# A change to a kernel

A Trainium2 kernel in Tile. Each change is traced through the code before it is run; then its result is given, and at the end why.

## The inputs

From the reference program:

~~~python
D_MODEL = 1024
BATCH = 1
SEQ = 512
DEPTH = 2
F_WIDTH = D_MODEL
F_GROUP_DIM = 128
F_GROUPS = F_WIDTH // F_GROUP_DIM
RET_HEADS = 4
RET_DK = D_MODEL // RET_HEADS
RET_DV = D_MODEL // RET_HEADS
RET_QK = RET_HEADS * RET_DK
RET_V = RET_HEADS * RET_DV
CHUNK = 128
ROPE_BASE = 10000.0
DECAY_OFFSET_FWD = 0.0
DECAY_OFFSET_BWD = 0.5
D_FF = 2816
CONV_WIDTH = 3
N_MOD = 6
EPS = 1e-6
IN_SIZES = (F_WIDTH, RET_QK, RET_QK, RET_V, RET_V, D_MODEL, D_MODEL)
D_IN = F_WIDTH + 2 * RET_QK + 2 * RET_V + 2 * D_MODEL
DEPTH_2 = 1
CTX_LEN = 256
GRID_W = 64
N_MOD_2 = 9
M_HEADS = 4
M_HD = 128
M_W = M_HEADS * M_HD
CONV_W = 3
POOL_WINDOWS = (2, 4, 8, 16)
POOL_GROUPS = len(POOL_WINDOWS)
POOL_W = 512
POOL_GW = POOL_W // POOL_GROUPS
MIX_W = M_W + POOL_W
M_COLS = 3 * M_W + 4 * M_HEADS
IN_COLS = M_COLS + POOL_W
_drawn_inputs = setup_inputs
def setup_inputs(seed=0):
    out = dict(first_inputs(seed))
    for name, value in second_inputs(seed + 1).items():
        if name != "x":
            out[name + "_2"] = value
    return out
def setup_inputs(seed=0):
    import zlib
    import numpy as np
    out = dict(_drawn_inputs(seed))
    spreads = {}
    factors = {'norm1_g': 6.387,
     'norm2_g': 5.009,
     'conv_b': 5.343,
     'conv_b_2': 3.691,
     'i_bias_2': 8.0,
     'head_norm_2': 4.978}
    for name, (base, spread) in spreads.items():
        noise = np.random.default_rng([zlib.crc32(name.encode()), seed]).standard_normal(out[name].shape)
        drawn = base * np.exp(spread * noise) if base else spread * noise
        out[name] = __import__('jax').numpy.asarray(drawn.astype(out[name].dtype))
    for name, factor in factors.items():
        out[name] = (out[name] * factor).astype(out[name].dtype)
    return out
~~~

## The kernel

This version passes the check below. Parts that the changes do not touch are left out, as marked.

~~~python
import math
from contextlib import ExitStack
import numpy as np
import concourse.bass as bass
import concourse.tile as tile
from concourse import mybir
from concourse._compat import with_exitstack
from concourse.masks import make_identity
F32 = mybir.dt.float32
F32R = mybir.dt.float32r
BF16 = mybir.dt.bfloat16
I32 = mybir.dt.int32
AF = mybir.ActivationFunctionType
ALU = mybir.AluOpType
PSUM = bass.MemoryType.PSUM
P = 128
D = 1024
KD = D // P
S = 512
DEPTH = 2
DFF = 2816
NPAIR = DFF // P
HEADS = 4
CTX = 256
T2 = CTX + S
EPS = 1e-6
GROUPS1 = [(0, 5), (5, 10), (10, 16), (16, 22)]
GROUPS2 = [(0, 4), (4, 8), (8, 12), (12, 16), (16, 22)]
GROUPS3 = [(0, 6), (6, 12), (12, 18), (18, 22)]
HALVES = [(0, 256), (256, 512)]
RGUESS = 1596981248.0
RA, RB, RC, RD = -3.957985960161154, 4.58417016965793, -0.8428823065236795, 1.486394837158597
LEAD = 0.3741598747514828
WMAX = 1056
COLS = [
# ... lines 36 to 40 left out
COFF = {}
# ... lines 42 to 45 left out
NCOLS = _o
@with_exitstack
def tile_two_blocks(ctx: ExitStack, tc: tile.TileContext, I, out):
    nc = tc.nc
    pe, act, dve, pool_e, sp = nc.tensor, nc.scalar, nc.vector, nc.gpsimd, nc.sync
    cst = ctx.enter_context(tc.tile_pool(name="cst", bufs=1))
    xp = ctx.enter_context(tc.tile_pool(name="xp", bufs=1))
    wp = ctx.enter_context(tc.tile_pool(name="wp", bufs=4))
    hp = ctx.enter_context(tc.tile_pool(name="hp", bufs=8))
    tp = ctx.enter_context(tc.tile_pool(name="tp", bufs=6))
    crs = ExitStack()
    crp = crs.enter_context(tc.tile_pool(name="crp", bufs=1, side="right"))
    pp = ctx.enter_context(tc.tile_pool(name="pp", bufs=6, space=PSUM))
    sp_ = ctx.enter_context(tc.tile_pool(name="spp", bufs=2, space=PSUM))
    uid = [0]
    def nm(s):
        uid[0] += 1
        return f"{s}_{uid[0]}"
    def T(n=S, tag="t", pool=None, dt=F32, p=P, bufs=None):
        t = (pool or tp).tile([p, n], dt, tag=tag, name=nm(tag), bufs=bufs)
        return t
    def PS(n=S, tag="mm"):
        pool = pp if tag == "mm" else sp_
        return pool.tile([P, 512], F32, tag=tag, name=nm(tag))[:, :n]
    def f(ap):
        return ap.bitcast(F32)
    ident = cst.tile([P, P], F32, name="ident")
    make_identity(nc, ident)
    identL = cst.tile([P, P], F32, name="identL")
    dve.tensor_scalar(identL, ident, LEAD, None, op0=ALU.mult)
    meanc = cst.tile([P, 3], F32, name="meanc")
# ... lines 77 to 79 left out
    zero = cst.tile([1, P], BF16, name="zero")
    dve.memset(zero, 0.0)
    def col(name, i):
        o = COFF[name] + i
        return cols[:, o:o + 1]
    bgq = []
    bgr = [0.0, 0.0]
    def wload(src, n, p=P, eng=None):
        raw = wp.tile([P, WMAX], F32, tag="raw", name=nm("raw"), bufs=4)
        sp.dma_start(raw[:p, :n], src)
        w = wsplit(raw[:p, :n], n, p, eng)
        bgr[0] += bgr[1]
        while bgr[0] >= 1.0:
            bgr[0] -= 1.0
            if bgq:
                bgq.pop(0)()
        return w
    def wsplit(raw, n, p=P, eng=None):
        hi = wp.tile([P, WMAX], F32R, tag="whi", name=nm("whi"))
        lo = wp.tile([P, WMAX], F32R, tag="wlo", name=nm("wlo"))
        act.activation(hi[:p, :n], raw, AF.Copy)
        (eng or dve).tensor_tensor(lo[:p, :n], raw, f(hi[:p, :n]), op=ALU.subtract)
        return hi[:p, :n], lo[:p, :n]
    def whold(src, n, slots):
        raw = wp.tile([P, WMAX], F32, tag="raw", name=nm("raw"), bufs=4)
        sp.dma_start(raw[:, :n], src)
        hi, lo = slots()
        act.activation(hi, raw[:, :n], AF.Copy)
        dve.tensor_tensor(lo, raw[:, :n], f(hi), op=ALU.subtract)
        return hi, lo
    def wk(w, k, width=P):
        return w[0][:, k * width:(k + 1) * width], w[1][:, k * width:(k + 1) * width]
    def split(src, hi, lo, eng=None):
        act.activation(hi, src, AF.Copy)
        (eng or dve).tensor_tensor(lo, src, f(hi), op=ALU.subtract)
    def mm(outs, ws, first=True, last=True):
        n = len(ws)
        for k, (wh, wl) in enumerate(ws):
            for ps, r in outs:
                pe.matmul(ps, lhsT=wh, rhs=r[k][0], start=first and k == 0, stop=False)
                pe.matmul(ps, lhsT=wh, rhs=r[k][1], start=False, stop=False)
            for ps, r in outs:
                pe.matmul(ps, lhsT=wl, rhs=r[k][0], start=False, stop=last and k == n - 1)
    def rsqrt_small(m, n, tag="sy"):
# ... lines 124 to 139 left out
        return y
    def mean_sq(parts, n):
        nt = n // P
        pm = PS(nt, "sm")
        pe.matmul(pm, lhsT=zero, rhs=zero[:, 0:nt], start=True, stop=False)
        for i, (sq, mc) in enumerate(parts):
            for t in range(nt):
                pe.matmul(pm[:, t:t + 1], lhsT=sq[:, t * P:(t + 1) * P], rhs=meanc[:, mc:mc + 1],
                          start=False, stop=i == len(parts) - 1 and t == nt - 1)
        return pm
    def bcast(y, n):
        pr = PS(n, "sm")
        for t in range(n // P):
            pe.matmul(pr[:, t * P:(t + 1) * P], lhsT=y[:, t:t + 1].to_broadcast([P, P]), rhs=identL,
                      start=True, stop=True)
        return pr
    def rstd_bcast(parts, n):
        return bcast(rsqrt_small(mean_sq(parts, n), n // P), n)
    def sumsq(tiles, n, scale=None, tail=2, na=1):
        both = T() if scale else T(S, "acc", bufs=1)
        parts = [both[:, i * n:(i + 1) * n] for i in range(na)]
# ... lines 161 to 177 left out
    def cut(tiles, c):
        return [t[:, c[0]:c[1]] for t in tiles]
    def hslots(n, tags=("hh", "hl"), pool=None):
        return [((pool or hp).tile([P, n], F32R, tag=tags[0], name=nm(tags[0]), bufs=8),
                 (pool or hp).tile([P, n], F32R, tag=tags[1], name=nm(tags[1]), bufs=8)) for _ in range(KD)]
    def scale_shift(tiles, R, G, SH, h, c):
        n = c[1] - c[0]
        for k, t in enumerate(tiles):
            hi, lo = h[k][0][:, c[0]:c[1]], h[k][1][:, c[0]:c[1]]
            tt = T()[:, :n]
            dve.scalar_tensor_tensor(tt, t, G(k), R, op0=ALU.mult, op1=ALU.mult)
            act.activation(hi, tt, AF.Identity, bias=SH(k))
            dve.scalar_tensor_tensor(lo, tt, SH(k), f(hi), op0=ALU.add, op1=ALU.subtract)
    def norm_part(tiles, c, G, SH, h, tail=1):
        xs = cut(tiles, c)
        R = rstd_bcast(sumsq(xs, c[1] - c[0], tail=tail), c[1] - c[0])
        scale_shift(xs, R, G, SH, h, c)
    def silu_row(src, pool):
        b = pool.tile([P, D], F32, tag="crow", name=nm("crow"))
        sg = wp.tile([P, WMAX], F32, tag="raw", name=nm("csig"), bufs=4)[:, :D]
        sp.dma_start(b, src.to_broadcast([P, D]))
        act.activation(sg, b, AF.Sigmoid)
        dve.tensor_tensor(b, b, sg, op=ALU.mult)
        return b
    def modcols(src, dsts, idx, raws=None):
        for n_, i in enumerate(idx):
            if raws:
                raw = raws[n_]
            else:
                raw = wp.tile([P, WMAX], F32, tag="raw", name=nm("ada"), bufs=4)
                sp.dma_start(raw[:, :D], src[i])
            for vec, dst, lim in dsts:
                if i >= lim:
                    continue
                junk = T(D, dt=BF16)
                dve.scalar_tensor_tensor(junk, raw[:, :D], 1.0, vec, op0=ALU.mult, op1=ALU.mult,
                                         accum_out=dst[:, i:i + 1])
    def drain_bg(rate):
        while bgq:
            bgq.pop(0)()
        bgr[1] = rate
    def mcols(r, c):
        return [(hi[:, c[0]:c[1]], lo[:, c[0]:c[1]]) for hi, lo in r]
    def mtiles(srcs, rhs, parts, ws=None):
        ws = ws or [wload(s_, D) for s_ in srcs]
        pss = [PS() for _ in srcs]
        for c in parts:
            for w, ps in zip(ws, pss):
                mm([(ps[:, c[0]:c[1]], mcols(rhs, c))], [wk(w, k) for k in range(KD)])
        return pss
    def head_ws(up, nh):
        return {(j, half): wload(up[half * NPAIR + j], D, eng=pool_e) for j in range(nh) for half in (0, 1)}
    def ffn(segs, up, down, groups, act_fn, sink, fp, bufs, heads, tails, hold=True,
            ws=None, start=None, before_tail=None):
        order = []
        for j in range(NPAIR):
            order.append(("p", 0, j))
            for gi, (a, b) in enumerate(groups[:-1]):
                if min(b + 2, NPAIR) - 1 == j:
                    order.append(("d", gi, 0))
        hid = {}
        nh, hparts = heads
        first = {}
        ws = ws or head_ws(up, nh)
        ws = {jh: [wk(w, k) for k in range(KD)] for jh, w in ws.items()}
        xs_ = ExitStack()
        xw = None
        for j, half in [(j, half) for j in range(nh) for half in (0, 1)]:
            if (j, half) not in ws:
                xw = xw or xs_.enter_context(tc.tile_pool(name=nm("dw"), bufs=1, side="right"))
                raw = wp.tile([P, WMAX], F32, tag="raw", name=nm("raw"), bufs=4)
                sp.dma_start(raw[:, :D], up[half * NPAIR + j])
                ws[j, half] = []
                for i in (0, 1):
                    hl = [xw.tile([P, S], F32R, name=nm("dw")) for _ in (0, 1)]
                    split(raw[:, i * S:(i + 1) * S], *hl, eng=pool_e)
                    ws[j, half] += [wk(hl, k) for k in range(4)]
        for si, c in hparts:
            for j in range(nh):
                for half in (0, 1):
                    if (j, half, si) not in first:
                        first[j, half, si] = PS(segs[si][0])
                    mm([(first[j, half, si][:, c[0]:c[1]], mcols(segs[si][1], c))],
                       ws[j, half])
        xs_.close()
        if start:
            start()
        for kind, gi, j in order:
            if kind == "p":
                if j < nh:
                    pss = [[first[j, half, si] for si in range(len(segs))] for half in (0, 1)]
                else:
                    pss = [[PS(n) for n, _ in segs] for _ in (0, 1)]
                    for half in (0, 1):
                        w = wload(up[half * NPAIR + j], D)
                        mm([(pss[half][si], h) for si, (n, h) in enumerate(segs)],
                           [wk(w, k) for k in range(KD)])
                hid[j] = []
                for si, (n, h) in enumerate(segs):
                    hi = fp.tile([P, n], F32R, tag=f"dh{si}", name=nm("dh"), bufs=bufs)
                    lo = fp.tile([P, n], F32R, tag=f"dl{si}", name=nm("dl"), bufs=bufs)
                    v = act_fn(pss[0][si], pss[1][si], j, n)
                    split(v, hi, lo)
                    hid[j].append((hi, lo))
            else:
                a, b = groups[gi]
                for m in range(KD):
                    w = wload(down[m][:, a * P:b * P], (b - a) * P)
                    outs = [(PS(n), [hid[j][si] for j in range(a, b)]) for si, (n, h) in enumerate(segs)]
                    mm(outs, [wk(w, k) for k in range(b - a)])
                    for si, (n, h) in enumerate(segs):
                        sink(si, m, outs[si][0], (0, n), gi == 0)
        a, b = groups[-1]
        nb = (b - a) * P
        held = []
        hs_ = ExitStack()
        if hold:
            tw = hs_.enter_context(tc.tile_pool(name=nm("tw"), bufs=8))
            held = [whold(down[m][:, a * P:b * P], nb,
                          lambda: [tw.tile([P, nb], F32R, tag=t_, name=nm(t_)) for t_ in ("twh", "twl")])
                    for m in range(KD)]
        if before_tail:
            before_tail()
        for si, c, after in tails:
            for m in range(KD):
                w = held[m] if hold else wload(down[m][:, a * P:b * P], nb, eng=pool_e if si else dve)
                ps = PS(c[1] - c[0])
                mm([(ps, mcols([hid[j][si] for j in range(a, b)], c))], [wk(w, k) for k in range(b - a)])
                sink(si, m, ps, c, False)
            after(c)
        hs_.close()
    crow = silu_row(I["c"], crp)
    x = [xp.tile([P, S], F32, tag=f"x{k}", name=f"x{k}") for k in range(KD)]
    for k in range(KD):
        sp.dma_start(x[k], I["xT"][:, k * S:(k + 1) * S])
    sts = ExitStack()
    stp = sts.enter_context(tc.tile_pool(name="stp", bufs=6, side="right"))
    def ada_load(i):
        t = stp.tile([P, D], F32, tag="ada", name=nm("ada"))
        sp.dma_start(t, I["adaT"][0][i])
        return t
    ada = {i: ada_load(i) for i in (8, 0)}
    cols = cst.tile([P, NCOLS], F32, name="cols")
    sp.dma_start(cols, I["cols"])
    mods = []
    for l in range(DEPTH):
        raw = cst.tile([P, 48], F32, name=f"modr{l}")
        mod = cst.tile([P, 48], F32, name=f"mod{l}")
        g1 = cst.tile([P, 16], F32, name=f"gm{l}")
        mods.append((raw, mod, g1))
    def mod1(l, idx, raws=None):
        modcols(I["adaT"][l], [(crow, mods[l][0], 48)], idx, raws)
    def fin1(l, a, b):
        raw, mod, gm = mods[l]
        o = COFF["adab"] + l * 48
        dve.tensor_tensor(mod[:, a:b], raw[:, a:b], cols[:, o + a:o + b], op=ALU.add)
        for c0, gname, dst in ((8, "n1g", 0), (32, "n2g", 8)):
            if a <= c0 < b:
                go = COFF[gname] + l * 8
                dve.scalar_tensor_tensor(gm[:, dst:dst + 8], mod[:, c0:c0 + 8], 1.0,
                                         cols[:, go:go + 8], op0=ALU.add, op1=ALU.mult)
    def token_mix(l, h, after, before_tail, ws, mo, mp):
        raw, mod, gm = mods[l]
        win = I["winT"][l]
        yr = []
        with tc.tile_pool(name=f"ret{l}", bufs=1) as rp:
            cosT = rp.tile([P, S], F32, name=nm("cosT"))
            sinT = rp.tile([P, S], F32, name=nm("sinT"))
            sp.dma_start(cosT, I["rope_c"])
            sp.dma_start(sinT, I["rope_s"])
            def qk_of(hd):
                srcs = [win[8 + 2 * hd], win[9 + 2 * hd], win[16 + 2 * hd], win[17 + 2 * hd]]
                if hd == 0 and l == 0:
                    return hq["qk0"]
                if hd == 0:
                    return mtiles(srcs, h, HALVES, ws)
                return mtiles(srcs[:2], h, [(0, S)]) + mtiles(srcs[2:], h, [(0, S)])
            def yr_slot():
                return [mp.tile([P, S], F32R, tag=t_, name=nm(t_), bufs=8) for t_ in ("yrh", "yrl")]
            pend = []
            def rot(pss, nme):
                r = []
                for e in (0, 1):
                    m1, m2 = T(), T()
                    dve.tensor_tensor(m1, pss[0], cosT if e == 0 else sinT, op=ALU.mult)
                    dve.tensor_tensor(m2, pss[1], sinT if e == 0 else cosT, op=ALU.mult)
                    dve.tensor_tensor(m1, m1, m2, op=ALU.subtract if e == 0 else ALU.add)
                    hi = rp.tile([P, S], F32R, tag=f"{nme}h{e}", name=nm(nme))
                    lo = rp.tile([P, S], F32R, tag=f"{nme}l{e}", name=nm(nme))
                    split(m1, hi, lo)
                    r.append((hi, lo))
                return r
            def qk_rot(hd, qq=None):
                qk = qq + mtiles([win[16 + 2 * hd], win[17 + 2 * hd]], h, [(0, S)]) if qq else qk_of(hd)
                return rot(qk[:2], "q"), rot(qk[2:], "k")
            q, kk = qk_rot(0)
            for hd in range(HEADS):
                dm = rp.tile([P, 896], F32, tag="dm", name=nm("dm"))
# ... lines 376 to 378 left out
                for lt in range(4):
# ... lines 380 to 390 left out
                    hi = rp.tile([P, 256], F32R, tag="vh", name=nm("vh"), bufs=4)
                    lo = rp.tile([P, 256], F32R, tag="vl", name=nm("vl"), bufs=4)
# ... lines 393 to 398 left out
                def scores(lt):
                    ps = PS()
                    mm([(ps, q)], [(kk[e][0][:, lt * P:(lt + 1) * P], kk[e][1][:, lt * P:(lt + 1) * P])
                                   for e in (0, 1)])
                    t = T()
                    dve.tensor_tensor(t, ps, dm[:, 384 - P * lt:896 - P * lt], op=ALU.mult)
                    hi = rp.tile([P, S], F32R, tag="ph", name=nm("ph"), bufs=3)
                    lo = rp.tile([P, S], F32R, tag="pl", name=nm("pl"), bufs=3)
                    split(t, hi, lo)
                    return hi, lo
                def values(lt, pr):
                    for e in (0, 1):
                        mm([(py[e], [pr])], [(vt[lt][0][:, e * P:(e + 1) * P], vt[lt][1][:, e * P:(e + 1) * P])],
                           first=lt == 0, last=lt == 3)
                sg, prs = [], []
                for e in (0, 1):
# ... lines 415 to 421 left out
                    s_ = rp.tile([P, S], F32, tag=f"sg{e}", name=nm("sg"))
# ... lines 423 to 435 left out
                acc = rp.tile([P, S], F32, tag="acc", name=nm("acc"))
# ... lines 437 to 448 left out
                def norm_head(acc=acc, yg=yg):
                    R = rstd_bcast([(acc, 1)], S)
                    for e in (0, 1):
                        hi, lo = yr_slot()
                        dve.tensor_tensor(yg[e], yg[e], R, op=ALU.mult)
                        split(yg[e], hi, lo)
                        yr.append((hi, lo))
# ... lines 456 to 458 left out
        pq = mo.enter_context(tc.tile_pool(name=f"pq{l}", bufs=1))
        with tc.tile_pool(name=f"fou{l}", bufs=1) as fp:
            gt_ = fp.tile([P, 317], F32, name=nm("dftg"))
            sp.dma_start(gt_, I["dft_g"])
            tabs = []
            for n_ in ("dft_c", "dft_s"):
                raw = wp.tile([P, WMAX], F32, tag="raw", name=nm("raw"), bufs=4)
                sp.dma_start(raw[:, :516], I[n_])
                hi = fp.tile([P, 516], F32R, name=nm("tbh"))
                lo = fp.tile([P, 516], F32R, name=nm("tbl"))
                split(raw[:, :516], hi, lo)
                tabs.append((hi, lo))
            asp = [[fp.tile([P, 8, 2], F32R, name=nm("asp")) for _ in (0, 1)] for st in (0, 1)]
            first_s = fp.tile([P, 8, 2], F32, name=nm("firsts"))
            def seq(outs, src, tab):
                mm([(outs, [(tab[0][:, st * 258:(st + 1) * 258], tab[1][:, st * 258:(st + 1) * 258])
                            for st in (0, 1)])], src)
            def split_bias(ps, bias, p):
                hi = pq.tile([P, 258], F32R, name=nm("pqh"))
                lo = pq.tile([P, 258], F32R, name=nm("pql"))
                if bias is None:
                    split(ps, hi[:p], lo[:p])
                else:
                    act.activation(hi[:p], ps, AF.Identity, bias=bias)
                    dve.scalar_tensor_tensor(lo[:p], ps, bias, f(hi[:p]), op0=ALU.add, op1=ALU.subtract)
                return hi[:p], lo[:p]
            for half in (0, 1):
                uc = fp.tile([P, 4, 258], F32, tag="uc", name=nm("uc"))
                Ue, Uo = [], []
                for g in range(4):
# ... lines 489 to 492 left out
                    ue = fp.tile([P, 256], F32, tag="ue", name=nm("ue"), bufs=5)
                    uo = fp.tile([P, 256], F32, tag="uo", name=nm("uo"), bufs=5)
# ... lines 495 to 499 left out
                for st in (0, 1):
# ... lines 501 to 507 left out
                    for dst, c0 in ((Ac, 0), (As, 65)):
                        hi = fp.tile([P, 4, 63], F32R, tag="ah", name=nm("ah"), bufs=4)
                        lo = fp.tile([P, 4, 63], F32R, tag="al", name=nm("al"), bufs=4)
# ... lines 511 to 517 left out
                first = fp.tile([P, 2], F32, tag="first", name=nm("first"), bufs=2)
# ... lines 519 to 529 left out
            first = fp.tile([P, 2], F32, tag="first", name=nm("first"), bufs=2)
# ... lines 531 to 534 left out
        with tc.tile_pool(name=f"mrg{l}", bufs=1) as gp:
            mg = []
            for m in range(8):
                rw = wp.tile([P, WMAX], F32, tag="raw", name=nm("rwf"), bufs=4)
# ... lines 539 to 543 left out
                wfs = gp.tile([16, P], F32, tag="wfs", name=nm("wfs"), bufs=1)
                sp.dma_start(wfs, I["wfS"][l, m])
                wfsh = gp.tile([16, P], F32R, tag="wfsh", name=nm("wfsh"), bufs=1)
                wfsl = gp.tile([16, P], F32R, tag="wfsl", name=nm("wfsl"), bufs=1)
# ... lines 548 to 572 left out
                hi = gp.tile([P, S], F32R, name=nm("mgh"))
                lo = gp.tile([P, S], F32R, name=nm("mgl"))
                split(sa, hi, lo)
                mg.append((hi, lo))
            def out_part(m, w, k0, c):
                ps = PS(c[1] - c[0])
                mm([(ps, mcols(mg[k0:k0 + 4], c))], [wk(w, k) for k in range(4)])
                dve.scalar_tensor_tensor(x[m][:, c[0]:c[1]], ps, mod[:, 16 + m:17 + m],
                                         x[m][:, c[0]:c[1]], op0=ALU.mult, op1=ALU.add)
            for m in range(8):
                out_part(m, wload(I["woutT"][l, m][:, 0:512], 512), 0, (0, S))
            held = [whold(I["woutT"][l, m][:, 512:1024], 512,
                          lambda: [mp.tile([P, S], F32R, tag=t_, name=nm(t_), bufs=8) for t_ in ("yrh", "yrl")])
                    for m in range(8)]
            before_tail()
            for c in HALVES:
                for m in range(8):
                    out_part(m, held[m], 4, c)
                after(c)
        mo.close()
    def conv(ps, wname, bname, wi, bi, n, taps):
        t = T()[:, :n]
        act.activation(t, ps, AF.Identity, bias=col(bname, bi), scale=col(wname, taps[1] + wi))
        dve.scalar_tensor_tensor(t[:, 1:n], ps[:, 0:n - 1], col(wname, taps[0] + wi), t[:, 1:n],
                                 op0=ALU.mult, op1=ALU.add)
        dve.scalar_tensor_tensor(t[:, 0:n - 1], ps[:, 1:n], col(wname, taps[2] + wi), t[:, 0:n - 1],
                                 op0=ALU.mult, op1=ALU.add)
        return t
    c2rows = []
    m2r = cst.tile([P, 2, 72], F32, name="m2r")
    m2 = cst.tile([P, 2, 72], F32, name="m2")
    G2 = cst.tile([P, 2, 24], F32, name="G2")
    Z2 = cst.tile([P, 2, 24], F32, name="Z2")
    def mod2(i):
        if not c2rows:
            c2rows.append(silu_row(I["c2"], crp))
        if i < 40 and len(c2rows) < 2:
            c2rows.append(silu_row(I["cc"], hq["pool"]))
        modcols(I["wmodT"], [(c2rows[0], m2r[:, 0, :], 72)] + ([(c2rows[1], m2r[:, 1, :], 40)] if i < 40 else []), [i])
    hq = {}
    def n1(l):
        raw, mod, gm = mods[l]
        hq["h"] = hslots(S)
        return lambda c: norm_part(x, c, lambda k: gm[:, k:k + 1], lambda k: mod[:, k:k + 1], hq["h"])
    def n2(l):
        raw, mod, gm = mods[l]
        hq["h"] = hslots(S)
        return lambda c: norm_part(x, c, lambda k: gm[:, 8 + k:9 + k], lambda k: mod[:, 24 + k:25 + k], hq["h"])
# ... lines 621 to 637 left out
    fgG = cst.tile([P, 8], F32, name="fgG")
    later = []
    def between(c):
        n = c[1] - c[0]
        nt = n // P
# ... lines 643 to 647 left out
        xs = cut(x, c)
# ... lines 649 to 656 left out
        r1 = rsqrt_small(p1s, nt, "r1_")
        scale_shift(xs, R12, lambda k: fgG[:, k:k + 1], lambda k: m2[:, 0, k:k + 1], hq["h"], c)
        later.append((xs, r1, n))
    def start0(mp):
# ... lines 661 to 669 left out
        R = rstd_bcast([(acc, 0)], S)
        h = hq["h"] = hslots(S)
        win = I["winT"][0]
        wks, pss = [], []
        def first_w(m):
            w = wload(win[m], D, eng=pool_e if m % 2 else dve)
            wks.append([wk(w, k) for k in range(KD)])
        def held_w(m):
            rw = wp.tile([P, WMAX], F32, tag="raw", name=nm("raw"), bufs=4)
            sp.dma_start(rw[:, :D], win[m])
            ks = []
            for j in (0, 1):
                hi, lo = (mp.tile([P, S], F32R, tag=t_, name=nm(t_), bufs=8) for t_ in ("yrh", "yrl"))
                split(rw[:, j * S:(j + 1) * S], hi, lo)
                ks += [wk((hi, lo), k) for k in range(4)]
            wks.append(ks)
# ... lines 686 to 690 left out
        for k in range(KD):
# ... lines 692 to 704 left out
            for i in (8 + k, k):
                dve.tensor_tensor(mod[:, i:i + 1], raw[:, i:i + 1], cols[:, o + i:o + i + 1], op=ALU.add)
            dve.scalar_tensor_tensor(gm[:, k:k + 1], mod[:, 8 + k:9 + k], 1.0, col("n1g", k),
                                     op0=ALU.add, op1=ALU.mult)
            tt = T()
            dve.scalar_tensor_tensor(tt, x[k], gm[:, k:k + 1], R, op0=ALU.mult, op1=ALU.mult)
            act.activation(h[k][0], tt, AF.Identity, bias=mod[:, k:k + 1])
            dve.scalar_tensor_tensor(h[k][1], tt, mod[:, k:k + 1], f(h[k][0]), op0=ALU.add, op1=ALU.subtract)
            for i, w in enumerate(wks):
                if len(pss) == i:
                    pss.append(PS())
                for j in range(k if i < 4 or k > 2 else 0, k + 1 if i < 4 or k > 1 else 0):
                    mm([(pss[i], h[j:j + 1])], [w[j]], first=j == 0, last=j == KD - 1)
        hq["qk0"], hq["g0"] = pss[:4], pss[4:]
        sts.close()
    for l in range(DEPTH):
        raw, mod, gm = mods[l]
        mo = ExitStack()
        mp = mo.enter_context(tc.tile_pool(name=f"mix{l}", bufs=1))
        if l == 0:
            start0(mp)
            for i in range(16, 24):
                bgq.append(lambda i=i: mod1(0, [i]))
            bgq.append(lambda: fin1(0, 16, 24))
            for i in range(24, 48):
                bgq.append(lambda i=i: mod1(0, [i]))
            bgq.append(lambda: fin1(0, 24, 48))
            bgr[1] = 0.6
        else:
            for i in range(40, 72):
                bgq.append(lambda i=i: mod2(i))
            bgr[1] = 0.5
        h = hq["h"]
        nxt = [None]
        def after_mix(c):
            if nxt[0] is None:
                nxt[0] = n2(l)
            nxt[0](c)
        nextw = {}
        def before_mix_tail():
            drain_bg(0.0)
            nextw["ffn"] = head_ws(I["upT"][l], 2)
        token_mix(l, h, after_mix, before_mix_tail, hq.get("ws"), mo, mp)
        h = hq["h"]
        def start_ffn():
            if l == 0:
                for i in range(48):
                    bgq.append(lambda i=i: mod1(1, [i]))
                bgq.append(lambda: fin1(1, 0, 48))
            else:
                for i in range(40):
                    bgq.append(lambda i=i: mod2(i))
            bgr[1] = 0.8 if l == 0 else 0.68
        def before_ffn_tail():
            drain_bg(0.0)
            if l == 0:
                hq["ws"] = [wload(I["winT"][1][m], D) for m in (8, 9, 16, 17)]
            else:
                hq["ws"] = head_ws(I["up2T"][0], 2)
        def geglu(pa, pb, j, n):
            taps = [l * 132 + i * 44 for i in range(3)]
            a = conv(pa, "convw", "convb", j, l * 44 + j, n, taps)
            b = conv(pb, "convw", "convb", 22 + j, l * 44 + 22 + j, n, taps)
            act.activation(a, a, AF.Gelu)
            dve.tensor_tensor(a, a, b, op=ALU.mult)
            return a
        def sink1(si, m, ps, c, first):
            dve.scalar_tensor_tensor(x[m][:, c[0]:c[1]], ps, mod[:, 40 + m:41 + m], x[m][:, c[0]:c[1]],
                                     op0=ALU.mult, op1=ALU.add)
        nx = [None]
        def after_ffn(c):
            if l == 0:
                if nx[0] is None:
                    nx[0] = n1(1)
                nx[0](c)
            else:
                between(c)
        hd_ = (3, [(0, c) for c in HALVES])
        with tc.tile_pool(name=f"ffn{l}", bufs=1) as fp:
            hq["pool"] = fp
            ffn([(S, h)], I["upT"][l], I["downT"][l], GROUPS1, geglu, sink1, fp, 8,
                hd_, [(0, c, after_ffn) for c in HALVES], ws=nextw["ffn"], start=start_ffn,
                before_tail=before_ffn_tail)
    def pre(tiles, c, w_, j, h):
        norm_part(tiles, c, lambda k: G2[:, w_, 8 * j + k:8 * j + k + 1],
                  lambda k: m2[:, w_, 24 * j + k:24 * j + k + 1], h)
    def post(tiles, zt, c, w_, j, tail=2, on_dve=()):
        n = c[1] - c[0]
        zs, xs = cut(zt, c), cut(tiles, c)
        R = rstd_bcast(sumsq(zs, n, tail=tail), n)
        for k in range(KD):
            dve.scalar_tensor_tensor(zs[k], zs[k], Z2[:, w_, 8 * j + k:8 * j + k + 1], R,
                                     op0=ALU.mult, op1=ALU.mult)
            (dve if k in on_dve else pool_e).tensor_tensor(xs[k], xs[k], zs[k], op=ALU.add)
    def swiglu(pa, pb, j, n):
        s_ = T()[:, :n]
        act.activation(s_, pa, AF.Sigmoid)
        dve.tensor_tensor(s_, s_, pa, op=ALU.mult)
        dve.tensor_tensor(s_, s_, pb, op=ALU.mult)
        return s_
    def sink2(zs):
        def go(si, m, ps, c, first):
            zz = zs[si][m][:, c[0]:c[1]]
            if first:
                act.activation(zz, ps, AF.Copy)
            else:
                dve.tensor_tensor(zz, zz, ps, op=ALU.add)
        return go
    CC = (0, CTX)
    crs.close()
    cps = ExitStack()
    cp = cps.enter_context(tc.tile_pool(name="ctxp", bufs=1, side="right"))
    xcs = ExitStack()
    xcp = xcs.enter_context(tc.tile_pool(name="xcp", bufs=1, side="right"))
    xc = [xcp.tile([P, CTX], F32, name=f"xc{k}") for k in range(KD)]
    for k in range(KD):
        sp.dma_start(xc[k], I["ctxT"][:, k * CTX:(k + 1) * CTX])
    hc = hslots(CTX, ("ch", "cl"), cp)
    pre(xc, CC, 1, 0, hc)
    for xs, r1, n in later:
        R1 = bcast(r1, n)
        for k in range(KD):
            dve.scalar_tensor_tensor(xs[k], xs[k], col("fing", k), R1, op0=ALU.mult, op1=ALU.mult)
    h = hq["h"]
    hn2 = [None]
    hc2 = hslots(CTX, ("ch", "cl"), cp)
    zcs = ExitStack()
    zcp = zcs.enter_context(tc.tile_pool(name="zcp", bufs=1, side="right"))
    z = [zcp.tile([P, S], F32, name=nm("z")) for k in range(KD)]
    zc = [zcp.tile([P, CTX], F32, name=nm("zc")) for k in range(KD)]
    with tc.tile_pool(name="ffa", bufs=1) as fp:
        def lat_end(c):
            if hn2[0] is None:
                hn2[0] = hslots(S)
            post(x, z, c, 0, 0)
            pre(x, c, 0, 1, hn2[0])
        def ctx_end(c):
            post(xc, zc, c, 1, 0)
        ffn([(S, h), (CTX, hc)], I["up2T"][0], I["down2T"][0], GROUPS2, swiglu, sink2([z, zc]), fp, 6,
            (2, [(0, HALVES[0]), (0, HALVES[1]), (1, CC)]),
            [(0, HALVES[0], lat_end), (0, HALVES[1], lat_end), (1, CC, ctx_end)], hold=False, ws=hq["ws"])
    zcs.close()
    h, hc = hn2[0], hc2
    with tc.tile_pool(name="ml", bufs=1) as mp, tc.tile_pool(name="ml2", bufs=1) as mp2:
        rows = mp.tile([36, 2], F32, name="rowc")
        sp.dma_start(rows, I["rowc"])
        dmk = mp.tile([P, 2, P], F32, name="dmk")
        sp.dma_start(dmk, I["dmk2"])
        wq = mp.tile([P, 4, P], F32, name="wq")
        wkk = mp.tile([P, 4, P], F32, name="wkk")
        sp.dma_start(wq, I["wq"])
        sp.dma_start(wkk, I["wk"])
        va = [mp.tile([P, 4, 130], F32, name=f"va{t}") for t in range(6)]
        gt = mp.tile([P, 6, 2, 36], F32, name="gt")
# ... lines 859 to 861 left out
        aT = mp.tile([P, 6, 36], F32, name="aT")
        eT = mp.tile([P, 4, 36], F32, name="eT")
        Mh = mp.tile([36, S], F32R, name="Mh")
        Ml = mp.tile([36, S], F32R, name="Ml")
        idr = mp.tile([36, 36], F32R, name="idr")
        act.activation(idr, ident[:36, :36], AF.Copy)
        so = [mp2.tile([P, S], F32, name=nm("so")) for _ in range(4)]
        us = [mp2.tile([P, T2], F32, name=nm("us")) for _ in range(4)]
        mixp = [None] * 8
        def mix_slot(m):
            mixp[m] = (hp.tile([P, S], F32R, tag="hh", name=nm("mxh"), bufs=8),
                       hp.tile([P, S], F32R, tag="hl", name=nm("mxl"), bufs=8))
            return mixp[m]
        def lhs(t, k):
            if t < 2:
                return tuple(a[:, t * P:(t + 1) * P] for a in hc[k])
            return tuple(a[:, (t - 2) * P:(t - 1) * P] for a in h[k])
# ... lines 879 to 895 left out
        def pool_out(g):
            ps = PS()
            pe.matmul(ps, lhsT=wpl[:, g, :], rhs=pools[g], start=True, stop=True)
            t = T()
            act.activation(t, ps, AF.Identity, scale=col("pscale", g))
            split(t, *mix_slot(4 + g))
# ... lines 902 to 912 left out
        gp = pls.enter_context(tc.tile_pool(name="poolp", bufs=1))
        wpl = gp.tile([P, 4, P], F32, name="wpl")
        sp.dma_start(wpl, I["wpool"])
        pools = []
        for g, win in enumerate((2, 4, 8, 16)):
# ... lines 918 to 920 left out
            u = gp.tile([P, S], F32, tag="pu", name=nm("pu"), bufs=4)
            act.activation(u, ps, AF.Copy)
            lo, hi = win // 2, win - 1 - win // 2
            rc = gp.tile([P, S], F32, tag="rc", name=nm("rc"))
            sp.dma_start(rc, I["rcnt"][g])
            a = gp.tile([P, 8, 80], F32, tag="pa", name=nm("pa"))
            pool_e.memset(a, 0.0)
            pool_e.tensor_copy(a[:, :, lo:lo + 64], u.rearrange("p (r c) -> p r c", r=8))
            b = gp.tile([P, 24, 64], F32, tag="pb", name=nm("pb"))
# ... lines 930 to 945 left out
        ga, gb, gc = [us[m][0:36] for m in (3, 2, 1)]
        segs = ((0, CTX), (CTX, T2))
        for dst, gi in ((ga, 0), (gb, 1)):
            for t0, nt in ((0, 2), (2, 4)):
# ... lines 950 to 955 left out
                act.activation(dst[32:36, c], ps[32:36, ::-1], AF.Identity, bias=rows[32:36, gi:gi + 1])
        dve.scalar_tensor_tensor(gc, gb, -1.0, gb, op0=ALU.mult, op1=ALU.max)
        act.activation(gc, gc, AF.Exp, scale=-1.0)
        act.activation(gc, gc, AF.Ln, bias=1.0)
        dve.scalar_tensor_tensor(gc, gb, 0.0, gc, op0=ALU.min, op1=ALU.subtract)
        dve.tensor_tensor_scan(gb, gc, gc, 0.0, op0=ALU.add, op1=ALU.bypass)
        dve.tensor_tensor(ga, ga, gb, op=ALU.subtract)
        dve.tensor_tensor_scan(gc, ga, ga, 0.0, op0=ALU.max, op1=ALU.max)
        dve.tensor_tensor(gb, gb, gc, op=ALU.add)
        act.activation(gb, gb, AF.Exp, scale=-1.0)
        def natural(dst, src):
            dve.tensor_copy(dst[0:32], src[0:32])
            for a, b in segs:
                dve.tensor_copy(dst[32:36, a:b], src[32:36, a:b][:, ::-1])
        for o_, ps in zip(so, mtiles([I["win2T"][4 + m] for m in range(4)], h, [(0, S)])):
            act.activation(o_, ps, AF.Sigmoid)
        natural(us[0][0:36], gc)
        split(us[0][0:36, CTX:T2], Mh, Ml)
        natural(gc, ga)
        pt1 = PS(216, "sm")
        for t in range(6):
            pe.matmul(pt1[:, t * 36:(t + 1) * 36], lhsT=gc[:, t * P:(t + 1) * P], rhs=ident[:36, :36],
                      start=True, stop=True)
        dve.tensor_copy(aT.rearrange("p t r -> p (t r)"), pt1)
        natural(ga, gb)
        pt2 = PS(144, "sm")
        for t in range(4):
            pe.matmul(pt2[:, t * 36:(t + 1) * 36], lhsT=ga[:, (t + 2) * P:(t + 3) * P],
                      rhs=ident[:36, :36], start=True, stop=True)
        dve.tensor_copy(eT.rearrange("p t r -> p (t r)"), pt2)
        for m in range(4):
            pool_out(m)
            w = wload(I["win2T"][m], D)
            pl, pc = PS(), PS(CTX)
            mm([(pl, h), (pc, hc)], [wk(w, k) for k in range(KD)])
            for ps, a, b in ((pc, 0, CTX), (pl, CTX, T2)):
                t = conv(ps, "convw2", "convb2", m, m, b - a, [0, 4, 8])
                s_ = T()[:, :b - a]
                act.activation(s_, t, AF.Sigmoid)
# ... lines 995 to 997 left out
        zx = mp2.tile([P, S], F32, name="zx")
        with tc.tile_pool(name="hd", bufs=1) as gp:
            def ex_tiles(hd):
                if hd % 2:
                    return [gp.tile([P, S], F32, tag="ex", name=nm("ex"), bufs=12) for _ in range(12)]
                both = [wp.tile([P, WMAX], F32R, tag=t_, name=nm("exw")) for _ in range(3) for t_ in ("whi", "wlo")]
                return [f(b_[:, j * S:(j + 1) * S]) for b_ in both for j in (0, 1)]
            def head_in(hd):
                q = gp.tile([P, S], F32, tag="q", name=nm("q"), bufs=2)
                kt = gp.tile([P, T2], F32, tag="k", name=nm("k"), bufs=2)
                ps = PS()
                pe.matmul(ps, lhsT=wq[:, hd, :], rhs=us[hd][:, CTX:T2], start=True, stop=True)
                act.activation(q, ps, AF.Copy)
                for a, b in ((0, CTX), (CTX, T2)):
# ... lines 1012 to 1056 left out
            def head_sum(hd, ex):
                hn = gp.tile([P, 4, P], F32, tag="hn", name=nm("hn"), bufs=2)
# ... lines 1059 to 1084 left out
            def head_out(hd, hn):
                pt = PS()
                for t in range(4):
                    pe.matmul(pt[:, t * P:(t + 1) * P], lhsT=hn[:, t, :], rhs=identL, start=True, stop=True)
                t_ = T()
                dve.scalar_tensor_tensor(t_, pt, col("hnorm", hd), so[hd], op0=ALU.mult, op1=ALU.mult)
                split(t_, *mix_slot(hd))
# ... lines 1092 to 1098 left out
            sk = sink2([z])
            def out_part(m, w, k0, c):
                ps = PS(c[1] - c[0])
                mm([(ps, mcols(mixp[k0:k0 + 4], c))], [wk(w, k) for k in range(4)])
                sk(0, m, ps, c, k0 == 4)
            for m in range(KD):
                out_part(m, wload(I["wout2T"][m][:, 512:1024], 512), 4, (0, S))
                if m == 2:
                    head_out(3, hn)
        with tc.tile_pool(name="wo", bufs=1) as gp:
            held = [whold(I["wout2T"][m][:, 0:512], 512,
                          lambda: [gp.tile([P, S], F32R, tag=t_, name=nm(t_), bufs=8) for t_ in ("woh", "wol")])
                    for m in range(KD)]
            headw = head_ws(I["up2T"][1], 2)
            hlast = [(hp.tile([P, S], F32R, tag="hh", name=nm("hh"), bufs=8),
                      hp.tile([P, S], F32R, tag="hl", name=nm("hl"), bufs=8)) for _ in range(4)] + mixp[0:4]
            for c in HALVES:
                for m in range(KD):
                    out_part(m, held[m], 0, c)
                post(x, z, c, 0, 1)
                pre(x, c, 0, 2, hlast)
    zp = ctx.enter_context(tc.tile_pool(name="zp", bufs=1))
    z = [zp.tile([P, S], F32, name=nm("z")) for k in range(KD)]
    def finish(c):
        post(x, z, c, 0, 2, on_dve=(1, 3, 5, 7) if c[0] else ())
        for k in range(KD):
            (sp if k % 2 else act).dma_start(out[:, k * S + c[0]:k * S + c[1]], x[k][:, c[0]:c[1]])
    with tc.tile_pool(name="ffb", bufs=1) as fp:
        ffn([(S, hlast)], I["up2T"][1], I["down2T"][1], GROUPS3, swiglu, sink2([z]), fp, 8,
            (3, [(0, c) for c in HALVES]), [(0, c, finish) for c in HALVES], ws=headw)
def _consts():
    c = {}
# ... lines 1131 to 1157 left out
        def cnt(n):
            t = np.arange(n)
            return np.minimum(t + hi, n - 1) - np.maximum(t - lo, 0) + 1.0
# ... lines 1161 to 1163 left out
def _mt(w):
    K, M = w.shape
    return w.reshape(K // P, P, M // P, P).transpose(2, 1, 0, 3).reshape(M // P, P, K)
def _colp(v):
    return v.reshape(-1, P).T
# ... lines 1169 to 1191 left out
    r1 = wf[:, :, :, 1:64]
# ... lines 1193 to 1195 left out
    ws = i["w_fourier"].reshape(DEPTH, 8, P, D)[:, :, [0, 64], :]
# ... lines 1197 to 1215 left out
def kernel(**inputs):
# ... lines 1217 to 1221 left out
    for name, a in arrays.items():
        aps[name] = nc.dram_tensor(name, a.shape, mybir.dt.from_np(a.dtype), kind="ExternalInput").ap()
    out = nc.dram_tensor("out", (P, KD * S), F32, kind="ExternalOutput").ap()
# ... lines 1225 to 1230 left out
~~~

## The check

Each version is built for the chip and then run in the instruction-level simulator with its race detector on. The run must end, and the outputs must be finite and agree with the reference within bounds. A version can fail by a data race, a semaphore race, a deadlock, NaN or inf, wrong values, a read of memory that it has not written, or a refusal by the build. The simulator fills memory that was never written with NaN and refuses most reads of bytes that still belong to an earlier tile. Tile gives a tile its slot at its first write; tiles of one tag take their slots in the order in which the code first writes them, while other ready work may be reordered; a deadlock over slots is found when the kernel is built.

## Change 1, to the kernel above

~~~diff
--- before.py
+++ after.py
@@ -218,17 +218,20 @@
         bgr[1] = rate
     def mcols(r, c):
         return [(hi[:, c[0]:c[1]], lo[:, c[0]:c[1]]) for hi, lo in r]
-    def mtiles(srcs, rhs, parts, ws=None):
+    def mtiles(srcs, rhs, parts, ws=None, mid=None):
         ws = ws or [wload(s_, D) for s_ in srcs]
         pss = [PS() for _ in srcs]
         for c in parts:
             for w, ps in zip(ws, pss):
                 mm([(ps[:, c[0]:c[1]], mcols(rhs, c))], [wk(w, k) for k in range(KD)])
+                if mid and ps is pss[1]:
+                    mid()
+                    mid = None
         return pss
     def head_ws(up, nh):
         return {(j, half): wload(up[half * NPAIR + j], D, eng=pool_e) for j in range(nh) for half in (0, 1)}
     def ffn(segs, up, down, groups, act_fn, sink, fp, bufs, heads, tails, hold=True,
-            ws=None, start=None, before_tail=None):
+            ws=None, start=None, before_tail=None, mid=None, defer=False):
         order = []
         for j in range(NPAIR):
             order.append(("p", 0, j))
@@ -259,6 +262,9 @@
                         first[j, half, si] = PS(segs[si][0])
                     mm([(first[j, half, si][:, c[0]:c[1]], mcols(segs[si][1], c))],
                        ws[j, half])
+                if mid:
+                    mid()
+                    mid = None
         xs_.close()
         if start:
             start()
@@ -298,14 +304,33 @@
                     for m in range(KD)]
         if before_tail:
             before_tail()
-        for si, c, after in tails:
+        pend = None
+        for ti, (si, c, after) in enumerate(tails):
+            def tail_ws(m):
+                return held[m] if hold else wload(down[m][:, a * P:b * P], nb, eng=pool_e if si else dve)
+            def tail_mm(m, w, ps, k0, k1):
+                mm([(ps, mcols([hid[j][si] for j in range(a + k0, a + k1)], c))],
+                   [wk(w, k) for k in range(k0, k1)], first=k0 == 0, last=k1 == b - a)
+            early = {}
+            if ti == 0:
+                for m in range(4):
+                    early[m] = tail_ws(m), PS(c[1] - c[0])
+                    tail_mm(m, *early[m], 0, b - a - 1)
             for m in range(KD):
-                w = held[m] if hold else wload(down[m][:, a * P:b * P], nb, eng=pool_e if si else dve)
-                ps = PS(c[1] - c[0])
-                mm([(ps, mcols([hid[j][si] for j in range(a, b)], c))], [wk(w, k) for k in range(b - a)])
+                if m == 4 and pend:
+                    pend()
+                if m in early:
+                    w, ps = early[m]
+                    tail_mm(m, w, ps, b - a - 1, b - a)
+                else:
+                    w, ps = tail_ws(m), PS(c[1] - c[0])
+                    tail_mm(m, w, ps, 0, b - a)
                 sink(si, m, ps, c, False)
-            after(c)
+            pend = lambda after=after, c=c: after(c)
         hs_.close()
+        if defer:
+            return pend
+        pend()
     crow = silu_row(I["c"], crp)
     x = [xp.tile([P, S], F32, tag=f"x{k}", name=f"x{k}") for k in range(KD)]
     for k in range(KD):
@@ -336,7 +361,7 @@
                 go = COFF[gname] + l * 8
                 dve.scalar_tensor_tensor(gm[:, dst:dst + 8], mod[:, c0:c0 + 8], 1.0,
                                          cols[:, go:go + 8], op0=ALU.add, op1=ALU.mult)
-    def token_mix(l, h, after, before_tail, ws, mo, mp):
+    def token_mix(l, h, after, before_tail, ws, mo, mp, mid=None):
         raw, mod, gm = mods[l]
         win = I["winT"][l]
         yr = []
@@ -350,7 +375,7 @@
                 if hd == 0 and l == 0:
                     return hq["qk0"]
                 if hd == 0:
-                    return mtiles(srcs, h, HALVES, ws)
+                    return mtiles(srcs, h, HALVES, ws, mid)
                 return mtiles(srcs[:2], h, [(0, S)]) + mtiles(srcs[2:], h, [(0, S)])
             def yr_slot():
                 return [mp.tile([P, S], F32R, tag=t_, name=nm(t_), bufs=8) for t_ in ("yrh", "yrl")]
@@ -585,11 +610,14 @@
                           lambda: [mp.tile([P, S], F32R, tag=t_, name=nm(t_), bufs=8) for t_ in ("yrh", "yrl")])
                     for m in range(8)]
             before_tail()
-            for c in HALVES:
-                for m in range(8):
-                    out_part(m, held[m], 4, c)
-                after(c)
+            for m in range(8):
+                out_part(m, held[m], 4, HALVES[0])
+            for m in range(8):
+                if m == 4:
+                    after(HALVES[0])
+                out_part(m, held[m], 4, HALVES[1])
         mo.close()
+        return lambda: after(HALVES[1])
     def conv(ps, wname, bname, wi, bi, n, taps):
         t = T()[:, :n]
         act.activation(t, ps, AF.Identity, bias=col(bname, bi), scale=col(wname, taps[1] + wi))
@@ -717,6 +745,7 @@
                     mm([(pss[i], h[j:j + 1])], [w[j]], first=j == 0, last=j == KD - 1)
         hq["qk0"], hq["g0"] = pss[:4], pss[4:]
         sts.close()
+    mid = None
     for l in range(DEPTH):
         raw, mod, gm = mods[l]
         mo = ExitStack()
@@ -744,7 +773,7 @@
         def before_mix_tail():
             drain_bg(0.0)
             nextw["ffn"] = head_ws(I["upT"][l], 2)
-        token_mix(l, h, after_mix, before_mix_tail, hq.get("ws"), mo, mp)
+        mid = token_mix(l, h, after_mix, before_mix_tail, hq.get("ws"), mo, mp, mid)
         h = hq["h"]
         def start_ffn():
             if l == 0:
@@ -772,7 +801,7 @@
             dve.scalar_tensor_tensor(x[m][:, c[0]:c[1]], ps, mod[:, 40 + m:41 + m], x[m][:, c[0]:c[1]],
                                      op0=ALU.mult, op1=ALU.add)
         nx = [None]
-        def after_ffn(c):
+        def after_ffn(c, l=l, nx=nx):
             if l == 0:
                 if nx[0] is None:
                     nx[0] = n1(1)
@@ -782,9 +811,9 @@
         hd_ = (3, [(0, c) for c in HALVES])
         with tc.tile_pool(name=f"ffn{l}", bufs=1) as fp:
             hq["pool"] = fp
-            ffn([(S, h)], I["upT"][l], I["downT"][l], GROUPS1, geglu, sink1, fp, 8,
-                hd_, [(0, c, after_ffn) for c in HALVES], ws=nextw["ffn"], start=start_ffn,
-                before_tail=before_ffn_tail)
+            mid = ffn([(S, h)], I["upT"][l], I["downT"][l], GROUPS1, geglu, sink1, fp, 8,
+                      hd_, [(0, c, after_ffn) for c in HALVES], ws=nextw["ffn"], start=start_ffn,
+                      before_tail=before_ffn_tail, mid=mid, defer=True)
     def pre(tiles, c, w_, j, h):
         norm_part(tiles, c, lambda k: G2[:, w_, 8 * j + k:8 * j + k + 1],
                   lambda k: m2[:, w_, 24 * j + k:24 * j + k + 1], h)
@@ -972,22 +1001,22 @@
         natural(us[0][0:36], gc)
         split(us[0][0:36, CTX:T2], Mh, Ml)
         natural(gc, ga)
-        pt1 = PS(216, "sm")
-        for t in range(6):
-            pe.matmul(pt1[:, t * 36:(t + 1) * 36], lhsT=gc[:, t * P:(t + 1) * P], rhs=ident[:36, :36],
-                      start=True, stop=True)
-        dve.tensor_copy(aT.rearrange("p t r -> p (t r)"), pt1)
         natural(ga, gb)
-        pt2 = PS(144, "sm")
-        for t in range(4):
-            pe.matmul(pt2[:, t * 36:(t + 1) * 36], lhsT=ga[:, (t + 2) * P:(t + 3) * P],
-                      rhs=ident[:36, :36], start=True, stop=True)
-        dve.tensor_copy(eT.rearrange("p t r -> p (t r)"), pt2)
+        def by_token(src, dst, t0, nt):
+            pt = PS(36 * nt, "sm")
+            for t in range(nt):
+                pe.matmul(pt[:, t * 36:(t + 1) * 36], lhsT=src[:, (t0 + t) * P:(t0 + t + 1) * P],
+                          rhs=ident[:36, :36], start=True, stop=True)
+            dve.tensor_copy(dst.rearrange("p t r -> p (t r)"), pt)
         for m in range(4):
             pool_out(m)
             w = wload(I["win2T"][m], D)
             pl, pc = PS(), PS(CTX)
             mm([(pl, h), (pc, hc)], [wk(w, k) for k in range(KD)])
+            if m == 0:
+                by_token(gc, aT, 0, 6)
+            elif m == 1:
+                by_token(ga, eT, 2, 4)
             for ps, a, b in ((pc, 0, CTX), (pl, CTX, T2)):
                 t = conv(ps, "convw2", "convb2", m, m, b - a, [0, 4, 8])
                 s_ = T()[:, :b - a]
@@ -1112,11 +1141,16 @@
             headw = head_ws(I["up2T"][1], 2)
             hlast = [(hp.tile([P, S], F32R, tag="hh", name=nm("hh"), bufs=8),
                       hp.tile([P, S], F32R, tag="hl", name=nm("hl"), bufs=8)) for _ in range(4)] + mixp[0:4]
-            for c in HALVES:
-                for m in range(KD):
-                    out_part(m, held[m], 0, c)
+            def out_end(c):
                 post(x, z, c, 0, 1)
                 pre(x, c, 0, 2, hlast)
+            for m in range(KD):
+                out_part(m, held[m], 0, HALVES[0])
+            for m in range(KD):
+                if m == 4:
+                    out_end(HALVES[0])
+                out_part(m, held[m], 0, HALVES[1])
+            out_end(HALVES[1])
     zp = ctx.enter_context(tc.tile_pool(name="zp", bufs=1))
     z = [zp.tile([P, S], F32, name=nm("z")) for k in range(KD)]
     def finish(c):
~~~

### Trace

1. The hunks, in order.
- `mtiles` gains `mid`, called once after the second weight of the first part.
- `ffn` gains `mid` and `defer`; `mid` runs after the first `hparts` entry.
- The `ffn` tail splits four first-half groups into an early part and a final product, delays each `after(c)` to `m == 4` of the next tail, and returns the last one if `defer` is set. It touches "mm" banks, `held`, and `whi`/`wlo`.
- `token_mix` takes `mid`, passes it to `mtiles`, calls `after(HALVES[0])` inside the second half, and returns a lambda for `HALVES[1]`.
- The layer loop sets `mid = None`, then carries `mid` through `token_mix` and `ffn`; `after_ffn` binds `l` and `nx`.
- `by_token` moves two transposes into the `m` loop; they use "sm" banks, `us[1]`, `us[3]`, `aT`, `eT`.
- The second out projection gets `out_end`, with the first call at `m == 4`.

2. Tail split. Does an accumulation group lose its start or its pairing? GROUPS1 ends with `(16, 22)`, so `b - a` is 6. The early call is `tail_mm(m, w, ps, 0, 5)`: hidden tiles 16 to 20 with weight slices 0 to 4, `start` on the first product only, no stop. The later call `(5, 6)` takes hidden 21 with slice 5, `first` False, `last` True. GROUPS3 ends with 4 members: ranges 0 to 3 and 3 to 4. The Trainium skill's page on PSUM says that a `first_mm` clears bits over the whole bank in the quadrants written, so two open groups in one bank would damage each other; here each `PS` is a [P, 512] F32 tile, 2 KiB, a bank of its own. Four open groups fit in six "mm" slots.

3. Can the early weights exhaust slots where `hold=False`? `early` makes four `wload` calls, and `whi`, `wlo` and `raw` have 4 slots each. The fifth `wload` comes at `m = 4`, after the final products of early 0 to 3 have been written in the code, so slot 0 has its last reader ahead of it. That closes the doubt. The `hold=True` tails take weights from `tw`, with 8 slots.

4. Late binding of closures. `pend = lambda after=after, c=c: after(c)` fixes both values. `after_ffn(c, l=l, nx=nx)` keeps layer 0's values when it runs in layer 1. `after_mix` is not bound by defaults, but its deferred call happens in the `ffn` of the same layer. `n1` and `n2` return lambdas reading `hq["h"]` at call time; between the two halves of either norm nothing replaces `hq["h"]`.

5. Deferred mix half, layer 0. `after(HALVES[0])` runs `n2(0)`, making `hq["h"]`, and writes columns 0:256. `h = hq["h"]` then follows `token_mix`. In `ffn`, the first `hparts` entry reads columns 0:256; `mid()` then writes 256:512; the second entry reads 256:512. The writer stands before the reader. `x` columns 256:512 come from the `out_part` calls, which precede the return. The norm uses "sm" banks and T tiles, while the six head groups fill the "mm" banks. `mo.close()` closes nothing that `mid` reads. The order holds.

6. Deferred `ffn` half, layer 0 into layer 1. `after_ffn(HALVES[0])` runs at `m == 4` of the second tail, makes `n1(1)`'s tiles and writes 0:256. `ffn` returns the lambda for 256:512. `token_mix(1, ...)` hands it to `mtiles(srcs, h, HALVES, ws, mid)`. There `ps is pss[1]` holds at the second weight of the first part, so columns 256:512 are written before the second part reads them. `mod` of layer 1 is complete, since `drain_bg(0.0)` ran in `before_ffn_tail`.

7. Deferred `ffn` half, layer 1. Who calls it? The loop's last trip stores `mid = ffn(..., defer=True)`, a lambda for `after_ffn(HALVES[1])`, which for `l == 1` means `between((256, 512))`. The first half, `between((0, 256))`, did run at `m == 4` of the second tail. After the loop come `pre`, `post`, `swiglu`, `sink2`, `crs.close()`, the context loads, `pre(xc, CC, 1, 0, hc)`, the `later` loop, and the call `ffn([(S, h), (CTX, hc)], ..., hold=False, ws=hq["ws"])`. All of these are printed, and no hunk touches them. None calls `mid()` and the `ffa` call passes no `mid=`. The lambda is dropped.

8. What then is missing? `between` is partly left out, but its printed end writes `scale_shift(xs, R12, ..., hq["h"], c)` only for the columns in `c`, and appends one entry to `later`. With one call, `later` has one entry, so `x` columns 256:512 miss the `fing` scaling. More directly, `h[k]` hi and lo columns 256:512 have no writer. `h = hq["h"]` is taken after the `later` loop. The `ffa` heads are `(2, [(0, HALVES[0]), (0, HALVES[1]), (1, CC)])`; the second entry issues `mm` with `mcols(segs[0][1], (256, 512))`, which reads those columns of all eight tile pairs.

9. Could `h` still be the earlier norm's tile, with both halves written? The line that makes new tiles for this norm lies in the unseen part. If the tiles are new, as in `n1` and `n2`, they take "hh"/"hl" slots last held by `n2(1)`, so 256:512 still belongs to the earlier tiles. If the old tiles were reused, the numbers would be stale, a wrong-value failure instead. The `ffa` read is met before any output leaves.

10. `by_token`. `gc` is `us[1]`, read in trip 0; `us[1]` is overwritten in trip 1. `ga` is `us[3]`, read in trip 1 ahead of trip 3. `natural(ga, gb)` now precedes the `aT` transposes, but these read `gc`, already filled by `natural(gc, ga)`. Slices 0 to 5 and 2 to 5 match the old ones, and widths 216 and 144 fit a bank.

11. `out_end(HALVES[0])` writes columns 0:256 of `hlast`, four of them `mixp[0:4]`; the remaining `out_part` calls read columns 256:512. The columns are disjoint, and all eight first-half products precede it.

12. Forecast. The other moves keep every writer ahead of its reader. The fault of steps 7 and 8 is certain on every schedule, because the writing instructions are never emitted. It should show first as a read of columns 256:512 of `h` that still hold an earlier tile's bytes; wrong values are the lesser alternative.

Verdict before the run: it reads memory that it has not written, or goes out of bounds (chance of passing: 3 in 100).

### Result

The version read memory that it had not written, or went out of bounds.

~~~text
RuntimeError: Attempt to read data for sbuf tensor hh_3063_15491 (id: 2590) accessed memory that's potentially conflicting with
  - hh_2475_12313 (line 181, id: 2092)
~~~

## Trying a fix

Steps 7 to 9 found it: layer 1's `ffn` returns the lambda for `between((256, 512))` and nobody calls it. In the message, `hh_3063_15491` (id 2590) is the tile read; `hh_2475_12313` (line 181, id 2092) is the slot's earlier holder, likely from `n2(1)`.

~~~diff
--- before.py
+++ after.py
@@ -814,5 +814,5 @@
             mid = ffn([(S, h)], I["upT"][l], I["downT"][l], GROUPS1, geglu, sink1, fp, 8,
                       hd_, [(0, c, after_ffn) for c in HALVES], ws=nextw["ffn"], start=start_ffn,
-                      before_tail=before_ffn_tail, mid=mid, defer=True)
+                      before_tail=before_ffn_tail, mid=mid, defer=l == 0)
     def pre(tiles, c, w_, j, h):
         norm_part(tiles, c, lambda k: G2[:, w_, 8 * j + k:8 * j + k + 1],
~~~

Layer 1's `ffn` now runs its last `pend()` itself, with pool `ffn1` still open as before the change. That writes columns 256:512 of `hq["h"]` and gives `later` its second entry before the scaling loop. The handover from layer 0 to layer 1 and all moves to `m == 4` remain. No tile or pool is added. The remaining risk is a later fault in `ffa`, `by_token` or `out_end` that this read hid; their printed orders hold. Chance of passing: 87 in 100.

The patched version passed the check.

The run confirms that emitting `between((256, 512))` inside layer 1's `ffn` removes the refused read and leaves nothing else for the check to find; the patched version was not run on a chip. This cures the fault. It gives up the handover of that half to the `ffa` heads. Passing it there as `mid` would also need the `later` loop moved after it. No hunk was tested alone.

## Why change 1 failed

The deciding rule is the check's: it refuses most reads of bytes that still belong to an earlier tile, here the `ffa` head matmuls' read of `h`, and Tile orders only instructions that are emitted. Before the change, the tail loop of `ffn` called `after(c)` at the end of every tail, so both halves of the norm were written before `ffn` returned.

A chip would be harmed: by the code the writes do not exist, so the matmuls would take stale columns, and half of `x` would miss the `fing` scaling (not run).

The trace in hindsight. The forecast before the first run was right. Step 7 decided it: "The lambda is dropped", with step 8 following the missing columns to the second head entry. Steps 1 and 5 place `mid()` in `ffn` wrongly: its `if mid:` is indented inside `for j in range(nh)`, so it runs after the two `j == 0` products of the first `hparts` entry and not after the whole entry. The remaining products of that entry read columns 0:256 only, so step 5's order still holds. The message settles step 9's doubt, which rested on the left-out part of `between`: the failure was a refused read over an earlier tile and not stale numbers. Step 10's "`us[1]` is overwritten in trip 1", and its trip 3 for `us[3]`, rest on left-out lines, so the try's words that the printed order of `by_token` holds rest partly on them too. The moves of steps 2 to 6, 10 and 11 stand unaltered in the patched version.

To carry over. When a change makes a routine return its last piece of work for a later caller, follow the returned callable out of the loop's last trip, and check that it is called before the first read of what it writes.
